# A change to a kernel

A Trainium2 kernel in Tile. Each change is traced through the code before it is run; then its result is given, and at the end why.

## The inputs

From the reference program:

~~~python
D_MODEL = 1024
BATCH = 1
SEQ = 1024
DEPTH = 1
CHUNK = 64
Q_BLOCK = 128
HEAD_DIM = 64
FOX_HEADS = 8
SB_HEADS = 8
FOX_WIDTH = FOX_HEADS * HEAD_DIM
SB_WIDTH = SB_HEADS * HEAD_DIM
MIX_WIDTH = FOX_WIDTH + SB_WIDTH
IN_SPLITS = (FOX_WIDTH, FOX_WIDTH, FOX_WIDTH, FOX_WIDTH, FOX_HEADS,
             SB_WIDTH, SB_WIDTH, SB_WIDTH, SB_WIDTH)
IN_WIDTH = 4 * FOX_WIDTH + FOX_HEADS + 4 * SB_WIDTH
DEEPNORM_ALPHA = (2.0 * DEPTH) ** 0.25
DEEPNORM_BETA = (8.0 * DEPTH) ** -0.25
LN_EPS = 1e-5
kernel_name = "hybrid_fox_stickbreaking_deepnorm_adaln"
_drawn_inputs = setup_inputs
def setup_inputs(seed: int = 0) -> dict:
    key = jax.random.key(seed)
    ks = jax.random.split(key, 16)
    x = jax.random.normal(ks[0], (BATCH, SEQ, D_MODEL), jnp.float32)
    c = jax.random.normal(ks[1], (BATCH, D_MODEL), jnp.float32)
    w_ada = jax.random.normal(ks[2], (DEPTH, D_MODEL, 3 * D_MODEL), jnp.float32) * (0.5 * D_MODEL ** -0.5)
    b_ada = 0.02 * jax.random.normal(ks[3], (DEPTH, 3 * D_MODEL), jnp.float32)
    col_scale = []
    for idx, w in enumerate(IN_SPLITS):
        is_value = idx in (2, 6)
        col_scale.append(jnp.full((w,), DEEPNORM_BETA if is_value else 1.0, jnp.float32))
    col_scale = jnp.concatenate(col_scale)
    w_in = jax.random.normal(ks[4], (DEPTH, D_MODEL, IN_WIDTH), jnp.float32) * (D_MODEL ** -0.5) * col_scale
    b_f = 2.0 + 0.5 * jax.random.normal(ks[5], (DEPTH, FOX_HEADS), jnp.float32)
    w_out = jax.random.normal(ks[6], (DEPTH, MIX_WIDTH, D_MODEL), jnp.float32) * (MIX_WIDTH ** -0.5) * DEEPNORM_BETA
    ln_g = 1.0 + 0.02 * jax.random.normal(ks[7], (DEPTH, D_MODEL), jnp.float32)
    ln_b = 0.02 * jax.random.normal(ks[8], (DEPTH, D_MODEL), jnp.float32)
    return {"x": x, "c": c, "w_ada": w_ada, "b_ada": b_ada, "w_in": w_in, "b_f": b_f,
            "w_out": w_out, "ln_g": ln_g, "ln_b": ln_b}
def setup_inputs(seed=0):
    import zlib
    import numpy as np
    out = dict(_drawn_inputs(seed))
    spreads = {}
    factors = {'b_ada': 8.0, 'b_f': 64.0, 'ln_g': 8.19, 'ln_b': 8.56}
    for name, (base, spread) in spreads.items():
        noise = np.random.default_rng([zlib.crc32(name.encode()), seed]).standard_normal(out[name].shape)
        drawn = base * np.exp(spread * noise) if base else spread * noise
        out[name] = __import__('jax').numpy.asarray(drawn.astype(out[name].dtype))
    for name, factor in factors.items():
        out[name] = (out[name] * factor).astype(out[name].dtype)
    return out
~~~

## The kernel

This version passes the check below.

~~~python
from contextlib import ExitStack
import concourse.bass as bass
import concourse.tile as tile
from concourse import mybir
from concourse.masks import make_identity
from concourse._compat import with_exitstack
F32 = mybir.dt.float32
F32R = mybir.dt.float32r
AF = mybir.ActivationFunctionType
ALU = mybir.AluOpType
P = 128
SEQ = 1024
D = 1024
NB = 8
NPAIR = 8
HD = 64
EPS = 1e-5
ALPHA = 2.0 ** 0.25
SCALE = HD ** -0.5
MASKED = -1.0e30
BIG = 3.0e38
@with_exitstack
def tile_hybrid_layer(
    ctx: ExitStack,
    tc: tile.TileContext,
    x: bass.AP,
    c_t: bass.AP,
    b_ss: bass.AP,
    b_gate: bass.AP,
    w_ss: bass.AP,
    w_gate: bass.AP,
    w_qkg: bass.AP,
    w_vf: bass.AP,
    w_v: bass.AP,
    b_f: bass.AP,
    w_out: bass.AP,
    ln_g: bass.AP,
    ln_b: bass.AP,
    out: bass.AP,
):
    nc = tc.nc
    cp = ctx.enter_context(tc.tile_pool(name="const", bufs=1))
    sb = ctx.enter_context(tc.tile_pool(name="sb", bufs=1))
    ps = ctx.enter_context(tc.tile_pool(name="ps", bufs=1, space=bass.MemoryType.PSUM))
    dr = ctx.enter_context(tc.tile_pool(name="dr", bufs=1, space=bass.MemoryType.DRAM))
    def big(tag, bufs, name, dt=F32, shape=None):
        return sb.tile(shape or [P, 1024], dt, tag=tag, bufs=bufs, name=name)
    def att_tile(name, dt=F32):
        return big("att", 6, name, dt)
    def pt_tile(name, dt=F32R, shape=None):
        return big("pt", 3, name, dt, shape or [P, 2, 1024])
    def acc_tile(name):
        return ps.tile([P, 512], F32, tag="acc", bufs=2, name=name)
    def pv_tile(name, which=0):
        return ps.tile([P, 512], F32, tag=f"pv{which}", bufs=1, name=name)
    def t_tile(name):
        return ps.tile([P, 512], F32, tag="T", bufs=2, name=name)
    def s_tile(name):
        return ps.tile([P, 2, 512], F32, tag="S", bufs=1, name=name)
    RING = 5
    WARM = (4, 1, 1, 0, 0)
    NORM_ON = {6: nc.vector, 7: nc.vector}
    FLOG = 4
    FROW = 8
    GATE = 10
    SPACE = 5
    BEHIND = 1
    def after(*instructions):
        stack = ExitStack()
        for i in instructions:
            stack.enter_context(tc.issue_after(i.ins))
        return stack
    ident = cp.tile([P, P], F32, tag="ident", name="ident")
    make_identity(nc, ident)
    causal = cp.tile([P, P], F32, tag="causal", name="causal")
    nc.gpsimd.memset(causal, 0.0)
    nc.gpsimd.affine_select(out=causal, in_=causal, pattern=[[-1, P]], base=0,
                            channel_multiplier=1, compare_op=ALU.is_ge, fill=MASKED)
    ones = cp.tile([P, 1], F32, tag="ones", name="ones")
    nc.gpsimd.memset(ones, 1.0)
    half = cp.tile([P, 1], F32R, tag="half", name="half")
    nc.gpsimd.memset(half.bitcast(F32), 0.5)
    qz = [[cp.tile([P, P], F32R, tag=f"qz{h}{b}", name=f"qz{h}{b}") for b in range(2)] for h in range(2)]
    for h in range(2):
        for t in qz[h]:
            nc.gpsimd.memset(t.bitcast(F32), 0.0)
    gate = cp.tile([P, D], F32, tag="gate", name="gate")
    mhalf = cp.tile([P, 1], F32, tag="mhalf", name="mhalf")
    nc.gpsimd.memset(mhalf, -0.5)
    y_dr = dr.tile([NPAIR, P, SEQ], F32, tag="y_dr", name="y_dr")
    wo_dr = dr.tile([2, NPAIR, P, D], F32, tag="wo_dr", name="wo_dr")
    f_dr = dr.tile([8, SEQ], F32, tag="f_dr", name="f_dr")
    def raw_tile(name):
        return sb.tile([P, 528], F32, tag="wraw", bufs=2, name=name)
    def ring_w(key):
        return [sb.tile([P, 528], F32R, tag=tag, bufs=RING, name=f"{tag}_{key}") for tag in ("whi", "wlo")]
    def fetch_w(key, src, n, scale=None, home=None):
        raw = raw_tile(f"raw_{key}")[:, :n]
        nc.sync.dma_start(raw, src)
        if scale is not None:
            nc.gpsimd.tensor_tensor(raw, raw, scale, op=ALU.mult)
        hi, lo = home or ring_w(key)
        nc.gpsimd.tensor_scalar(hi[:, :n], raw, 1.0, 1.0, op0=ALU.mult, op1=ALU.mult)
        nc.gpsimd.tensor_tensor(lo[:, :n], raw, hi.bitcast(F32)[:, :n], op=ALU.subtract)
        return hi, lo
    def fetch_half(p, m, h):
        return fetch_w(f"{p}_{m}_{h}", w_qkg[p, m, h], 512)
    def fetch_m(p, m):
        return [fetch_half(p, m, h) for h in range(2)]
    E = mybir.EngineType
    pe_order = tc.manual_schedule(engines={E.PE})
    pe_order.__enter__()
    start_order = tc.manual_schedule(engines={E.SP})
    start_order.__enter__()
    c_sb = cp.tile([P, NB], F32, tag="c_sb", name="c_sb")
    xt, wss_sb, late_x = [], [], []
    def load_x(t):
        if t == 6:
            late_x.append(pt_tile("x_67", F32))
        xi = att_tile(f"x_{t}") if t < 6 else late_x[0][:, t - 6, :]
        nc.sync.dma_start(xi, x[t * P:(t + 1) * P, :])
        xt.append(xi)
    def load_ss(kb):
        t = sb.tile([P, 2, D], F32, tag="v", bufs=3, name=f"wss_{kb}")
        for a in ((0, 1), (1, 2)) if kb < 6 else ((0, 2),):
            nc.sync.dma_start(t[:, a[0]:a[1], :], w_ss[kb, :, a[0]:a[1], :])
        wss_sb.append(t)
    bss_sb = cp.tile([P, NB, 2], F32, tag="bss", name="bss_sb")
    nc.scalar.dma_start(c_sb, c_t)
    nc.scalar.dma_start(bss_sb, b_ss)
    for t in range(2):
        load_x(t)
    nc.gpsimd.tensor_scalar_add(bss_sb[:, :, 0], bss_sb[:, :, 0], 1.0)
    cm = cp.tile([P, NB], F32, tag="cm", name="cm")
    sc = cp.tile([P, NB], F32, tag="sc", name="sc")
    nc.scalar.activation(cm, c_sb, AF.Sigmoid)
    nc.gpsimd.tensor_tensor(sc, cm, c_sb, op=ALU.mult)
    sc_all = s_tile("sc_all")
    def busy(n, acc):
        for _ in range(n):
            nc.tensor.matmul(acc.rearrange("p (a b) -> p a b", a=4), ident,
                             ident.rearrange("p (a b) -> p a b", a=1).to_broadcast([P, 4, P]),
                             start=True, stop=True)
    busy(WARM[0], sc_all[:, 0, :])
    for kt in range(NB):
        nc.tensor.matmul(sc_all[:, kt // 4, kt % 4 * P:][:, :P], sc[:, kt:kt + 1].to_broadcast([P, P]), ident,
                         start=True, stop=True)
    powed = [None]
    def ln_finish(st, name):
        mv = sb.tile([P, 2], F32, tag="mv", bufs=3, name=f"mv_{name}")
        nc.vector.bn_aggr(mv, st)
        rs = sb.tile([P, 2], F32, tag="rs", bufs=3, name=f"rs_{name}")
        nc.gpsimd.tensor_scalar_add(rs[:, 0:1], mv[:, 1:2], EPS)
        powed[0] = nc.gpsimd.tensor_tensor(rs[:, 0:1], rs[:, 0:1], mhalf, op=ALU.pow)
        return mv, rs
    def ln_stats(src, name):
        st = sb.tile([P, 3, 6], F32, tag="st", bufs=3, name=f"st_{name}")[:, :2, :]
        nc.vector.bn_stats(st[:, 0, :], src[:, 0:512])
        nc.vector.bn_stats(st[:, 1, :], src[:, 512:1024])
        return ln_finish(st, name)
    u_hi = [big(f"u{kb}", 1, f"uh_{kb}", F32R) for kb in range(NB)]
    u_lo = [big(f"v{kb}", 1, f"ul_{kb}", F32R) for kb in range(NB)]
    modc = cp.tile([P, NB, 2], F32, tag="modc", name="modc")
    norm = {}
    def norm_stats(t):
        mv, rs = norm[t] = ln_stats(xt[t], f"a{t}")
        if t not in NORM_ON:
            nc.gpsimd.tensor_scalar(rs[:, 1:2], mv[:, 0:1], rs[:, 0:1], -1.0, op0=ALU.mult, op1=ALU.mult)
    def norm_x(t, a=0, b=D):
        mv, rs = norm[t]
        xs = xt[t][:, a:b]
        if t in NORM_ON:
            return NORM_ON[t].tensor_scalar(xs, xs, mv[:, 0:1], rs[:, 0:1], op0=ALU.subtract, op1=ALU.mult)
        return nc.scalar.activation(xs, xs, AF.Identity, scale=rs[:, 0:1], bias=rs[:, 1:2])
    turn_of = []
    def in_turn(make, *args):
        with after(*turn_of):
            turn_of[:] = [make(*args)]
        return turn_of[0]
    def mod_part(kb, i):
        w = wss_sb[kb][:, i, :].rearrange("p (a b) -> p a b", a=2)
        return nc.vector.tensor_tensor_reduce(out=w, in0=sc_all, in1=w, op0=ALU.mult, op1=ALU.add, scale=1.0,
                                              scalar=bss_sb[:, kb, i:i + 1], accum_out=modc[:, kb, i:i + 1])
    def mod_terms(kb, parts=(0, 1)):
        for i in parts:
            in_turn(mod_part, kb, i)
    xT = {}
    def u_turn(kb, a=0, b=512, tp=None, tiles=None):
        tp = xT[kb, a] = tp or t_tile(f"xT_{kb}_{a}")
        for t in tiles or range(a // P, b // P):
            nc.tensor.transpose(tp[:, t * P - a:t * P - a + P], xt[t][:, kb * P:(kb + 1) * P], ident)
    def u_round(kb, a=0, b=512):
        full = xT[kb, a][:, :b - a]
        nc.scalar.activation(u_hi[kb][:, a:b], full, AF.Identity, scale=modc[:, kb, 0:1], bias=modc[:, kb, 1:2])
        return nc.scalar.activation(full, full, AF.Identity, scale=modc[:, kb, 0:1], bias=modc[:, kb, 1:2])
    def u_split(kb):
        full = raw_tile(f"u_full_{kb}")[:, :512]
        psum = xT.pop((kb, 0))[:, :512]
        s, b = (modc[:, kb, i:i + 1] for i in range(2))
        nc.scalar.activation(u_hi[kb][:, :512], psum, AF.Identity, scale=s, bias=b)
        last = nc.scalar.activation(full, psum, AF.Identity, scale=s, bias=b)
        nc.gpsimd.tensor_tensor(u_lo[kb][:, :512], full, u_hi[kb].bitcast(F32)[:, :512], op=ALU.subtract)
        return last
    def u_rest(kb, a=0, b=512):
        return nc.vector.tensor_tensor(u_lo[kb][:, a:b], xT.pop((kb, a))[:, :b - a],
                                       u_hi[kb].bitcast(F32)[:, a:b], op=ALU.subtract)
    def evac_q(p, ch, acc, qst, heads):
        s = slice(ch * 512, ch * 512 + 512)
        for h in heads:
            r = slice(h * HD, h * HD + HD)
            o = slice((1 - h) * HD, (1 - h) * HD + HD)
            nc.scalar.activation(qst[h][r, s], acc[r, :], AF.Copy, scale=SCALE)
            nc.vector.scalar_tensor_tensor(qst[h][o, s], acc[r, :], SCALE, qst[h].bitcast(F32)[r, s],
                                           op0=ALU.mult, op1=ALU.subtract)
    def evac_k(p, ch, acc, kst, klo, heads):
        s = slice(ch * 512, ch * 512 + 512)
        for h in heads:
            r = slice(h * HD, h * HD + HD)
            o = slice((1 - h) * HD, (1 - h) * HD + HD)
            first = nc.scalar.copy(kst[h][r, s], acc[r, :])
            if ch == 1 and p in (2, 4, 6):
                key_casts[:] = [first]
            kf = kst[h].bitcast(F32)
            nc.sync.dma_start(kf[o, s], kf[r, s])
            last = nc.vector.tensor_tensor(klo[r, s], acc[r, :], kf[r, s], op=ALU.subtract)
        return first, last
    def evac_g(p, ch, acc, sg):
        s = slice(ch * 512, ch * 512 + 512)
        nc.scalar.activation(sg[:, s], acc, AF.Tanh, scale=0.5)
        nc.vector.scalar_tensor_tensor(sg[:, s], sg[:, s], 1.0, acc, op0=ALU.add, op1=ALU.mult)
    def m_step(acc, tiles, kt, ch):
        hi, lo = tiles[kt // 4]
        c = slice((kt % 4) * P, (kt % 4) * P + P)
        s = slice(ch * 512, ch * 512 + 512)
        nc.tensor.matmul(acc, hi[:, c], u_hi[kt][:, s], start=(kt == 0), stop=False)
        nc.tensor.matmul(acc, hi[:, c], u_lo[kt][:, s], start=False, stop=False)
        nc.tensor.matmul(acc, lo[:, c], u_hi[kt][:, s], start=False, stop=(kt == NB - 1))
    qst, kst, klo, sgt, vt = {}, {}, {}, {}, {}
    key_casts = []
    def make_q(p):
        qst[p] = [big("q", 4, f"q_{p}_{h}", F32R) for h in range(2)]
    def make_k(p):
        kst[p] = [big("k", 4, f"k_{p}_{h}", F32R) for h in range(2)]
        klo[p] = big("kl", 2, f"kl_{p}", F32R)
    def make_g(p):
        sgt[p] = big("sg", 2, f"sg_{p}")
    def evac_m(p, m, ch, acc, heads=(0, 1)):
        if m == 0:
            evac_q(p, ch, acc, qst[p], heads)
        elif m == 1:
            return evac_k(p, ch, acc, kst[p], klo[p], heads)
        else:
            evac_g(p, ch, acc, sgt[p])
    def gen_m(p, m):
        tiles = fetch_m(p, m)
        yield
        (make_q, make_k, make_g)[m](p)
        for ch in ((1, 0) if m == 2 and p >= 4 else (0, 1)):
            acc = acc_tile(f"m_{p}_{m}_{ch}")
            for kt in range(NB):
                m_step(acc, tiles, kt, ch)
                if kt == NB - 1:
                    evac_m(p, m, ch, acc)
                if kt % 2 == 1:
                    yield
    fsb = cp.tile([P, 8, NB], F32, tag="fsb", name="fsb")
    flf = cp.tile([P, 1 + 8 * NB], F32, tag="flf", name="flf")
    nc.gpsimd.memset(flf[:, 0:1], 0.0)
    later = cp.tile([P, 8, NB], F32, tag="later", name="later")
    nc.gpsimd.memset(later, 1.0)
    nc.gpsimd.memset(later[:, :, 0:1], 0.0)
    def make_v(g):
        for p in (2 * g, 2 * g + 1):
            vt[p] = sb.tile([P, NB, 256], F32R, tag="v", bufs=3, name=f"v_{p}")
    def v_tile(g, t, acc, quarters):
        n = 264 if g == 1 else 256
        ts_ = slice(t * P, (t + 1) * P)
        for kt in range(NB):
            hi, lo = quarters[kt // 2]
            s = slice((kt % 2) * n, (kt % 2) * n + n)
            nc.tensor.matmul(acc[:, :n], u_hi[kt][:, ts_], hi[:, s], start=(kt == 0), stop=False)
            nc.tensor.matmul(acc[:, :n], u_lo[kt][:, ts_], hi[:, s], start=False, stop=False)
            nc.tensor.matmul(acc[:, :n], u_hi[kt][:, ts_], lo[:, s], start=False, stop=(kt == NB - 1))
            if kt == 3:
                yield
        for i in range(2):
            v4 = vt[2 * g + i].rearrange("p t (x c) -> p t x c", c=HD)
            a4 = acc[:, i * P:(i + 1) * P].rearrange("p (x c) -> p x c", c=HD)
            nc.scalar.copy(v4[:, t, 0::3, :], a4)
            nc.vector.tensor_tensor(v4[:, t, 1:3, :], a4, v4.bitcast(F32)[:, t, 0::3, :],
                                    op=ALU.subtract)
        if g == 1:
            nc.vector.tensor_tensor(fsb[:, :, t], acc[:, 256:264], bf_sb, op=ALU.add)
        yield
    def gen_v(g, quarters=None, tiles=range(NB)):
        n = 264 if g == 1 else 256
        if quarters is None:
            quarters = []
            for h in range(4):
                src = w_vf[h] if g == 1 else w_v[g - (g > 1), h]
                quarters.append(fetch_w(f"v{g}_{h}", src, 2 * n))
        yield
        if g:
            make_v(g)
        for t in tiles:
            yield from v_tile(g, t, acc_tile(f"v_{g}_{t}"), quarters)
    def gen_forget():
        ff = fsb.rearrange("p h t -> p (h t)")
        ab = cp.tile([P, 64], F32, tag="fab", name="fab")
        lf = flf[:, 1:]
        nc.vector.scalar_tensor_tensor(ab, ff, -1.0, ff, op0=ALU.mult, op1=ALU.max)
        nc.scalar.activation(ab, ab, AF.Exp, scale=-1.0)
        nc.scalar.activation(ab, ab, AF.Ln, bias=1.0)
        for _ in range(FLOG):
            yield
        with after(*lows):
            nc.vector.scalar_tensor_tensor(lf, ff, 0.0, ab, op0=ALU.min, op1=ALU.subtract)
        pre = ff
        nc.vector.tensor_tensor_scan(pre, flf[:, 0:64], later.rearrange("p h t -> p (h t)"), initial=0.0,
                                     op0=ALU.add, op1=ALU.mult)
        for _ in range(FROW):
            yield
        scratch = att_tile("fscratch")
        tri, fr = scratch[:, :P], scratch[:64, P:2 * P]
        nc.gpsimd.memset(tri, 1.0)
        nc.gpsimd.affine_select(out=tri, in_=tri, pattern=[[1, P]], base=0,
                                channel_multiplier=-1, compare_op=ALU.is_ge, fill=0.0)
        fp = t_tile("fcum")[:, :64]
        nc.tensor.matmul(fp, tri, lf, start=True, stop=False)
        nc.tensor.matmul(fp, ones.to_broadcast([P, P]), pre, start=False, stop=True)
        fc = cp.tile([P, 64], F32, tag="fab", name="fc")
        nc.scalar.activation(fc, fp, AF.Copy, scale=-1.0)
        yield
        ft = t_tile("frow")[:64, :P]
        nc.tensor.transpose(ft, fc, ident)
        nc.scalar.copy(fr, ft)
        nc.sync.dma_start(f_dr.rearrange("h (t p) -> (h t) p", p=P), fr)
        yield
    fb = {}
    def load_fb(hh):
        fb[hh] = att_tile(f"fb_{hh}")
        nc.scalar.dma_start(fb[hh], f_dr[hh:hh + 1, :].to_broadcast([P, SEQ]))
    st_w, st_pt = {}, {}
    zq = {}
    turn = [0, 0]
    def att_query(u):
        p, h, i = u
        zq[u] = z = qz[h][turn[h] % 2]
        turn[h] += 1
        r = slice(h * HD, h * HD + HD)
        nc.scalar.copy(z[r, :], qst[p][h].bitcast(F32)[r, i * P:i * P + P])
    masks, scaled, lows = [], [], []
    def att_causal(u):
        p, h, i = u
        if p >= 4:
            if not masks:
                masks.append(pv_tile("causal_ps", 1)[:, :P])
                nc.vector.tensor_copy(masks[0], causal)
            f = fb[2 * (p - 4) + h]
            dg = slice(i * P, i * P + P)
            nc.vector.tensor_tensor(f[:, dg], f[:, dg], masks[0], op=ALU.add)
    def att_scores(u, following):
        p, h, i = u
        z = zq.pop(u)
        ke = (i + 1) * P
        ns = 1 if ke <= 512 else 2
        w = ke // ns
        qs = slice(i * P, i * P + P)
        if p >= 4:
            f = fb[2 * (p - 4) + h]
        S = s_tile(f"S_{p}_{h}_{i}")
        for s in range(ns):
            ks = slice(s * w, s * w + w)
            nc.tensor.matmul(S[:, s, :w], qst[p][h][:, qs], kst[p][h][:, ks], start=True, stop=False)
            nc.tensor.matmul(S[:, s, :w], z, klo[p][:, ks], start=False, stop=True)
        v3 = lambda a: a[:, :ke].rearrange("p (a b) -> p a b", a=ns)
        if p >= 4:
            a = att_tile(f"a_{p}_{h}_{i}")
            nm = sb.tile([P, 1], F32, tag="nm", bufs=4, name=f"nm_{p}_{h}_{i}")
            l = sb.tile([P, 1], F32, tag="l", bufs=4, name=f"l_{p}_{h}_{i}")
            with after(*lows):
                nc.vector.tensor_tensor_reduce(out=v3(a), in0=S[:, :ns, :w], in1=v3(f),
                                               op0=ALU.add, op1=ALU.min, scale=-1.0, scalar=BIG,
                                               accum_out=nm)
            if following:
                att_causal(following)
            nc.scalar.activation(a[:, :ke], a[:, :ke], AF.Exp, scale=-1.0, bias=nm, accum_out=l)
            nc.vector.reciprocal(l, l)
            scaled[:] = [*scaled[-3:],
                         nc.gpsimd.tensor_scalar(a[:, :ke], a[:, :ke], l, 1.0, op0=ALU.mult, op1=ALU.mult)]
            st_w[u] = a
        else:
            kp = att_tile(f"kp_{p}_{h}_{i}")
            be = att_tile(f"be_{p}_{h}_{i}")
            with after(*key_casts):
                nc.scalar.activation(v3(kp), S[:, :ns, :w], AF.Sigmoid, scale=-1.0)
            key_casts.clear()
            last_act = nc.scalar.activation(v3(be), S[:, :ns, :w], AF.Sigmoid)
            lo = max(ke - 512, 0)
            rv = kp[:, lo:ke][:, ::-1]
            last_dve = nc.vector.tensor_tensor_scan(rv, rv, floor[:, :ke - lo], initial=0.0,
                                                    op0=ALU.mult, op1=ALU.max)
            if lo:
                rv = kp[:, :lo][:, ::-1]
                last_dve = nc.vector.tensor_tensor_scan(rv, rv, floor[:, P:P + 1].to_broadcast([P, lo]),
                                                        initial=kp[:, lo:lo + 1], op0=ALU.mult, op1=ALU.max)
            nc.gpsimd.tensor_tensor(be[:, :ke - 1], be[:, :ke - 1], kp[:, 1:ke], op=ALU.mult)
            nc.gpsimd.memset(be[:, ke - 1:ke], 0.0)
            st_w[u] = be
            return last_act, last_dve
    def att_transpose(u, between=()):
        p, h, i = u
        a = st_w.pop(u)
        j, qo = i // 2, (i % 2) * P
        for g in range((i // 4) + 1):
            n = min(4, i + 1 - 4 * g)
            if (p, h, j, g) not in st_pt:
                st_pt[p, h, j, g] = pt_tile(f"pt_{p}_{h}_{j}_{g}", F32R, [P, 2, 4, 256])
            hi, lo = (st_pt[p, h, j, g][:, x] for x in range(2))
            tp = t_tile(f"T_{p}_{h}_{i}_{g}")
            for b in range(n):
                kb = 4 * g + b
                nc.tensor.transpose(tp[:, b * P:(b + 1) * P], a[:, kb * P:(kb + 1) * P], ident)
            t3 = tp[:, :n * P].rearrange("p (a b) -> p a b", a=n)
            nc.scalar.copy(hi[:, :n, qo:qo + P], t3)
            lows[:] = [nc.vector.tensor_tensor(lo[:, :n, qo:qo + P], t3, hi.bitcast(F32)[:, :n, qo:qo + P],
                                               op=ALU.subtract)]
            while between:
                att_pv(*between.pop(0))
    y_last = []
    def att_pv(p, h, j):
        acc = pv_tile(f"pv_{p}_{h}_{j}")
        last = 2 * j + 1
        acc2 = acc.rearrange("p (a b) -> p a b", a=2)
        for kb in range(last + 1):
            pt = st_pt[p, h, j, kb // 4][:, :, kb % 4]
            q0 = P if kb == last else 0
            nc.tensor.matmul(acc2[:, :, q0:], vt[p][:, kb, h * P:(h + 1) * P], pt[:, :, q0:],
                             start=(kb == 0), stop=(kb == last))
        r = slice(h * HD, h * HD + HD)
        o = slice((1 - h) * HD, (1 - h) * HD + HD)
        qs = slice(j * 256, j * 256 + 256)
        ty = sb.tile([P, 512], F32, tag="ty", bufs=2, name=f"ty_{p}_{h}_{j}")
        tm, yt = ty[:, :256], ty[:, 256:]
        nc.scalar.copy(tm[r, :], acc[o, :256])
        nc.vector.tensor_tensor(yt[r, :], acc[r, :256], tm[r, :], op=ALU.add)
        nc.vector.tensor_tensor(yt[r, :], acc[r, 256:], yt[r, :], op=ALU.add)
        nc.gpsimd.tensor_tensor(yt[r, :], yt[r, :], sgt[p][r, qs], op=ALU.mult)
        if p == NPAIR - 1:
            if not y_last:
                y_last.extend([big("sg", 2, "y7h", F32R), big("kl", 2, "y7l", F32R)])
            yh, yl = y_last
            nc.scalar.copy(yh[r, qs], yt[r, :])
            nc.gpsimd.tensor_tensor(yl[r, qs], yt[r, :], yh.bitcast(F32)[r, qs], op=ALU.subtract)
        else:
            nc.sync.dma_start(y_dr[p, r, qs], yt[r, :])
    def chain(gens):
        for g in gens:
            yield from g
    def beside(main, side):
        for x_ in main:
            next(side, None)
            yield
        for _ in side:
            pass
    START = ((0, 0), (0, 1), (0, 2), (1, 0), (1, 1))
    NW = 4
    xt_early = t_tile("xT_early")
    acc0 = [t_tile("st_q0"), acc_tile("st_k0"), acc_tile("st_g0"), pv_tile("st_q1"), pv_tile("st_k1", 1)]
    raw_w, split, split_at, used, early_w = {}, {}, {}, [0], []
    raws = []
    def start_raw(n):
        if used[0] % 2 == 0:
            raws.append(big("qk"[len(raws) // 4], 4, f"raws_{len(raws)}"))
        a = used[0] % 2 * 512
        used[0] += n
        return raws[-1][:, a:a + n * 512]
    def load_w4(kb, n=1):
        raw = start_raw(n).rearrange("p (m c) -> p m c", m=NW)
        src = w_qkg.rearrange("p m h k c -> (p m) h k c")[0:NW, kb // 4, :, kb % 4 * P:(kb % 4 + n) * P]
        nc.sync.dma_start(raw, src.rearrange("m k c -> k m c"))
        for d in range(n):
            raw_w["k", kb + d] = raw[:, :, d * P:(d + 1) * P]
    def load_w1(h, raw=None):
        raw = start_raw(1) if raw is None else raw
        nc.sync.dma_start(raw, w_qkg[START[NW][0], START[NW][1], h])
        raw_w["h", h] = raw.rearrange("p (m c) -> p m c", m=4)
    def start_split(key):
        if key[0] == "h" or key[1] < 3:
            hi, lo = ring_w("st" + key[0] + str(key[1]))
        else:
            if key[1] == 3:
                early_w.append(pt_tile("hw_34"))
            elif key[1] == 5:
                early_w.append(pt_tile("hw_56"))
            home = (early_w[-1][:, (key[1] - 3) % 2, :] if key[1] < 7 else big("sg", 2, "hw_7", F32R))
            hi, lo = home[:, :512], home[:, 512:]
        split[key] = hi, lo
        h3, l3 = (t[:, :512].rearrange("p (m c) -> p m c", m=4) for t in (hi, lo))
        split_at[key] = (nc.scalar.copy(h3, raw_w[key]),
                         nc.gpsimd.tensor_tensor(l3, raw_w[key], h3.bitcast(F32), op=ALU.subtract))
    def start_steps(ns, accs, kb, a=0, b=512, parts=(0, 1), ends=None):
        first, last = ends or (kb == 0, kb == NB - 1)
        s = slice(a, b)
        w = {}
        for n in ns:
            hi, lo = split[("k", kb) if n < NW else ("h", kb // 4)]
            at = n if n < NW else kb % 4
            w[n] = hi[:, at * P:at * P + P], lo[:, at * P:at * P + P]
        if 0 in parts:
            for i in range(2):
                for n in ns:
                    nc.tensor.matmul(accs[n], w[n][i], u_hi[kb][:, s], start=(first and i == 0), stop=False)
        if 1 in parts:
            for n in ns:
                nc.tensor.matmul(accs[n], w[n][0], u_lo[kb][:, s], start=False, stop=last)
    for t in range(2, 4):
        load_x(t)
    load_ss(0)
    load_w4(0)
    load_ss(1)
    load_w4(1)
    load_w1(0)
    load_ss(2)
    load_w4(2)
    load_ss(3)
    load_w4(3)
    load_w1(1)
    for t in range(4):
        norm_stats(t)
        if t:
            norm_x(t - 1)
    FIRST = 256
    norm_x(3, 0, FIRST)
    mod_terms(0)
    for t in range(4):
        u_turn(0, tp=xt_early, tiles=(t,))
        u_turn(1, tp=acc0[NW], tiles=(t,))
        busy(WARM[1 + t], acc0[NW - 1])
    start_split(("k", 0))
    rounded = u_split(0)
    mod_terms(1)
    with after(rounded):
        norm_x(3, FIRST, D)
    with after(rounded):
        start_split(("k", 1))
    load_ss(4)
    load_w4(4, 2)
    for p in range(2):
        make_q(p)
        make_k(p)
    ALL = range(NW + 1)
    v0_w, v0_raw = {}, {}
    spare = big("sg", 2, "v0_w2", F32R)
    v0_home = {2: (spare[:, :512], spare[:, 512:]),
               3: [sb.tile([P, 512], F32R, tag="ty", bufs=2, name=f"v0_w3_{x}") for x in range(2)]}
    def v0_load(n):
        if n == 0:
            home = sb.tile([P, 4, 512], F32R, tag="v", bufs=3, name="v0_home")
            v0_home.update({m: (home[:, 2 * m], home[:, 2 * m + 1]) for m in range(2)})
        v0_raw[n] = start_raw(1)
        nc.sync.dma_start(v0_raw[n], w_v[0, n])
    def v0_split(n):
        hi, lo = v0_w[n] = v0_home[n]
        nc.scalar.copy(hi, v0_raw[n])
        nc.gpsimd.tensor_tensor(lo, v0_raw[n], hi.bitcast(F32), op=ALU.subtract)
    for kb in range(NB):
        last = kb == NB - 1
        if last:
            start_steps(ALL[:2], acc0, kb)
            for n in range(2):
                evac_m(*START[n], 0, acc0[n])
            start_steps(ALL[2:], acc0, kb)
            break
        start_steps(ALL[:4], acc0, kb, parts=(0,))
        if kb == 0:
            u_turn(2, tp=xt_early)
        elif kb > 1:
            u_turn(kb + 1, tp=xt_early)
        with after(split_at["k", kb + 1][0]):
            rounded = u_split(kb + 1) if kb == 0 else u_round(kb + 1)
        if kb == 0:
            with after(rounded):
                start_split(("h", 0))
            mod_terms(2)
        else:
            parts = range(2 if kb + 2 < NB else 0)
            mod_terms(kb + 2, parts[:1])
            rest = in_turn(u_rest, kb + 1)
            mod_terms(kb + 2, parts[1:])
        if kb == 0:
            start_steps(ALL[:4], acc0, kb, parts=(1,))
        elif kb == 1:
            start_steps(ALL[:4], acc0, kb, parts=(1,))
            for k in range(2):
                start_steps(ALL[4:], acc0, k)
        else:
            start_steps(ALL[4:], acc0, kb, parts=(0,))
            start_steps(ALL, acc0, kb, parts=(1,))
        if kb + 2 < NB:
            start_split(("k", kb + 2))
        if kb == 2:
            start_split(("h", 1))
        if kb + 5 < NB:
            load_ss(kb + 5)
            if kb == 0:
                load_w4(6, 2)
        if kb == 2:
            for n in range(2):
                v0_load(n)
            load_x(4)
            for n in range(2, 4):
                v0_load(n)
            for t in range(5, NB):
                load_x(t)
        if kb == 5:
            with after(*split_at["k", NB - 1]):
                for n in range(4):
                    v0_split(n)
            norm_stats(4)
            norm_stats(5)
            norm_x(4)
            norm_x(5)
        if kb == 6:
            with after(rest):
                for t in (6, 7):
                    norm_stats(t)
                    norm_x(t)
            make_v(0)
    wg = {}
    def load_gate(kt):
        wg[kt] = att_tile(f"wg_{kt}")
        nc.sync.dma_start(wg[kt], w_gate[kt])
    def gate_term(kt, h):
        s = slice(h * 512, h * 512 + 512)
        if kt == 0:
            nc.vector.tensor_scalar(gate[:, s], wg[kt][:, s], sc[:, 0:1], None, op0=ALU.mult)
        else:
            nc.vector.scalar_tensor_tensor(gate[:, s], wg[kt][:, s], sc[:, kt:kt + 1], gate[:, s],
                                           op0=ALU.mult, op1=ALU.add)
    def gen_gate():
        b = att_tile("bg")
        nc.sync.dma_start(b, b_gate.to_broadcast([P, D]))
        for _ in range(GATE):
            yield
        parts = []
        for h in range(2):
            s = slice(h * 512, h * 512 + 512)
            hi, lo = (t[:, :512] for t in ring_w(f"gate_{h}"))
            nc.gpsimd.tensor_scalar(hi, gate[:, s], 1.0, 1.0, op0=ALU.mult, op1=ALU.mult)
            nc.gpsimd.tensor_tensor(lo, gate[:, s], hi.bitcast(F32), op=ALU.subtract)
            parts.append((hi, lo))
            for _ in range(2):
                yield
        for h in range(2):
            s = slice(h * 512, h * 512 + 512)
            gp = t_tile(f"gate_{h}")
            for i, part in enumerate(parts[h]):
                nc.tensor.matmul(gp, half.to_broadcast([P, P]), part, start=(i == 0), stop=(i == 1))
            nc.vector.scalar_tensor_tensor(gate[:, s], b[:, s], 0.5, gp, op0=ALU.mult, op1=ALU.add)
            yield
    def late_round(kb):
        u_turn(kb, 512, 1024)
        return u_round(kb, 512, 1024), u_rest(kb, 512, 1024)
    make_g(0)
    late_acc = s_tile("st_late")
    def v_first(t, acc):
        for _ in v_tile(0, t, acc, v0_w):
            pass
    v_first(0, late_acc[:, 0, :])
    v_first(1, t_tile("v_0_1"))
    for kt in range(4):
        load_gate(kt)
    v_first(2, late_acc[:, 1, :])
    with after(*late_round(0)):
        evac_m(*START[2], 0, acc0[2])
    rounded = late_round(1)
    v_first(3, acc_tile("v_0_3"))
    acc1 = [late_acc[:, 0, :], late_acc[:, 1, :], acc_tile("st_g0b")]
    evacs = [(3, 0), (3, 1), (4, 0), (4, 1)]
    for kb in range(NB):
        if kb + 2 < NB:
            rounded = late_round(kb + 2)
        start_steps(range(3), acc1, kb, 512, 1024)
        if kb < NB - 1:
            with after(rounded[1]):
                gate_term(kb, 0)
                gate_term(kb, 1)
        if kb < 4:
            load_gate(kb + 4)
        if kb < len(evacs):
            n, h = evacs[kb]
            with after(*rounded):
                evac_m(*START[n], 0, acc0[n], (h,))
    v0_w.update((n, fetch_w(f"v0_{n}b", w_v[0, n], 512)) for n in (2, 3))
    held = att_tile("st_held")
    first = nc.scalar.copy(held[:, :512], acc1[0])
    last = nc.vector.tensor_copy(held[:, 512:], acc1[1])
    with after(first, last):
        evac_m(*START[2], 1, acc1[2])
    with after(last):
        gate_term(NB - 1, 0)
        gate_term(NB - 1, 1)
    floor = pv_tile("floor", 1)
    nc.vector.memset(floor[:, P:], 0.0)
    nc.vector.tensor_copy(floor[:, :P], ident[:, ::-1])
    def gen_rest():
        accs = {n: acc_tile(f"st_{n}b") for n in (3, 4)}
        order_of = {3: (3, 4, 5, 6, 7, 0, 1, 2), 4: range(NB)}
        for n in (3, 4):
            for j, kb in enumerate(order_of[n]):
                start_steps((n,), accs, kb, 512, 1024, ends=(j == 0, j == NB - 1))
                if j == NB - 1:
                    evac_m(*START[n], 1, accs[n])
                if j % 2:
                    yield
    bf_sb = cp.tile([P, 8], F32, tag="bf", name="bf_sb")
    nc.sync.dma_start(bf_sb, b_f.to_broadcast([P, 8]))
    start_order.__exit__(None, None, None)
    wo = {}
    def load_wo(pr):
        hi = big(f"u{pr}", 1, f"woh_{pr}", F32R)
        lo = big(f"v{pr}", 1, f"wol_{pr}", F32R)
        nc.sync.dma_start(hi.bitcast(F32), wo_dr[0, pr])
        nc.sync.dma_start(lo.bitcast(F32), wo_dr[1, pr])
        wo[pr] = (hi, lo)
    def gen_split_out():
        for pr in range(NPAIR):
            for h in range(2):
                s = slice(h * 512, h * 512 + 512)
                with after(*scaled[BEHIND:BEHIND + 1]):
                    hi, lo = fetch_w(f"o{pr}_{h}", w_out[pr * P:(pr + 1) * P, s], 512, gate[:, s])
                nc.sync.dma_start(wo_dr[0, pr, :, s], hi.bitcast(F32)[:, :512])
                nc.sync.dma_start(wo_dr[1, pr, :, s], lo.bitcast(F32)[:, :512])
                for _ in range(SPACE):
                    yield
    lgb = {}
    def load_ln():
        lgb[0] = sb.tile([P, 2, D], F32, tag="v", bufs=3, name="lngb")
        nc.sync.dma_start(lgb[0][:, 0, :], ln_g.to_broadcast([P, D]))
        nc.sync.dma_start(lgb[0][:, 1, :], ln_b.to_broadcast([P, D]))
    y_t = {}
    def load_y(t):
        ts_ = slice(t * P, (t + 1) * P)
        for p0, n in ((0, 4), (4, 3)):
            raw = raw_tile(f"yr_{t}_{p0}")[:, :n * P]
            nc.sync.dma_start(raw.rearrange("p (a q) -> p a q", q=P),
                              y_dr[p0:p0 + n, :, ts_].rearrange("a p q -> p a q"))
            hi, lo = y_t[t, p0 // 4] = ring_w(f"y_{t}_{p0}")
            nc.gpsimd.tensor_scalar(hi[:, :n * P], raw, 1.0, 1.0, op0=ALU.mult, op1=ALU.mult)
            nc.gpsimd.tensor_tensor(lo[:, :n * P], raw, hi.bitcast(F32)[:, :n * P], op=ALU.subtract)
    o_acc = {}
    OUT_ORDER = (6, 7, 4, 5, 2, 3, 0, 1)
    def groups(t):
        return ((0, 512), (512, 832), (832, 1024)) if t == OUT_ORDER[-1] else ((0, 512), (512, 1024))
    def o_step(t, h, pr):
        if pr == 0:
            o_acc[t, h] = (t_tile if h == 2 else acc_tile)(f"o_{t}_{h}")
        acc = o_acc[t, h]
        if pr == NPAIR - 1:
            yh, yl = (v[:, t * P:(t + 1) * P] for v in y_last)
        else:
            yh, yl = (v[:, pr % 4 * P:][:, :P] for v in y_t[t, pr // 4])
        hi, lo = wo[pr]
        s = slice(*groups(t)[h])
        acc = acc[:, :s.stop - s.start]
        nc.tensor.matmul(acc, yh, hi[:, s], start=(pr == 0), stop=False)
        nc.tensor.matmul(acc, yl, hi[:, s], start=False, stop=False)
        nc.tensor.matmul(acc, yh, lo[:, s], start=False, stop=(pr == NPAIR - 1))
    res = {}
    def o_half(t, h):
        ts_ = slice(t * P, (t + 1) * P)
        s = slice(*groups(t)[h])
        ng = len(groups(t))
        if h == 0:
            xr = big("k", 4, f"xr_{t}")
            nc.sync.dma_start(xr, x[ts_, :])
            res[t] = (att_tile(f"r_{t}"), xr, sb.tile([P, 3, 6], F32, tag="st", bufs=3, name=f"st_b{t}")[:, :ng, :])
        r, xr, st = res[t]
        last = t == OUT_ORDER[-1]
        acc = o_acc[t, h][:, :s.stop - s.start]
        to = acc if last else r[:, s]
        nc.vector.scalar_tensor_tensor(to, xr[:, s], ALPHA, acc, op0=ALU.mult, op1=ALU.add)
        nc.vector.bn_stats(st[:, h, :], to)
        if h == ng - 1:
            mv, rs = ln_finish(st, f"b{t}")
            cuts = [slice(*g) for g in groups(t)]
            mid = [o_acc[t, j][:, :c.stop - c.start] if last else r[:, c] for j, c in enumerate(cuts)]
            def first(j):
                nc.vector.scalar_tensor_tensor(mid[j], mid[j], mv[:, 0:1], lgb[0][:, 0, cuts[j]],
                                               op0=ALU.subtract, op1=ALU.mult)
            def second(j):
                nc.vector.scalar_tensor_tensor(r[:, cuts[j]], mid[j], rs[:, 0:1], lgb[0][:, 1, cuts[j]],
                                               op0=ALU.mult, op1=ALU.add)
                (nc.scalar if j == 2 else nc.sync).dma_start(out[ts_, cuts[j]], r[:, cuts[j]])
            if not last:
                for j in range(2):
                    first(j)
                    second(j)
                return
            for j in (1, 0, 2):
                first(j)
            c = cuts[1]
            nc.scalar.activation(r[:, c], mid[1], AF.Copy, scale=rs[:, 0:1])
            nc.gpsimd.tensor_tensor(r[:, c], r[:, c], lgb[0][:, 1, c], op=ALU.add)
            nc.sync.dma_start(out[ts_, c], r[:, c])
            for j in (0, 2):
                second(j)
    def gen_out_first(t):
        for h in range(2):
            for pr in range(NPAIR - 1):
                o_step(t, h, pr)
                yield
    def gen_out_last(t):
        for h in range(2):
            o_step(t, h, NPAIR - 1)
            o_half(t, h)
            yield
    def gen_out(t):
        for h in range(len(groups(t))):
            for pr in range(NPAIR):
                o_step(t, h, pr)
                if pr == NPAIR - 1:
                    o_half(t, h)
                yield
    def gen_last_g(p):
        tiles = fetch_m(p, 2)
        yield
        make_g(p)
        accs = [acc_tile(f"m_{p}_2_{ch}") for ch in range(2)]
        for kt in range(NB):
            for ch in (1, 0):
                m_step(accs[ch], tiles, kt, ch)
            if kt == NB - 1:
                for ch in (1, 0):
                    evac_m(p, 2, ch, accs[ch])
            load_wo(kt)
            yield
    fillers = chain([
        beside(chain([gen_rest(), gen_v(0, v0_w, range(4, NB)), gen_m(1, 2)]), gen_gate()),
        gen_m(2, 0), gen_m(2, 1), gen_v(1),
        beside(chain([gen_m(2, 2), gen_m(3, 0), gen_m(3, 1), gen_m(3, 2)]), gen_forget()),
        gen_m(4, 0), gen_m(4, 1), gen_v(2),
        beside(chain([gen_m(4, 2), gen_m(5, 0), gen_m(5, 1), gen_m(5, 2),
                      gen_m(6, 0), gen_m(6, 1), gen_v(3), gen_m(6, 2),
                      gen_m(7, 0), gen_m(7, 1)]), gen_split_out()),
        gen_last_g(7),
    ])
    FILL = (26, 36, 34, 34, 36, 36, 29, 8)
    LEAD = 2
    LAG = 2
    W0 = 100.0
    OUT0 = 4
    TAIL = (2, 2, 2, 2, 2, 2, 4, 4, 4, 4, 8)
    G7 = 6
    HELD = {4: (1, 1), 5: (0, 0), 6: (1, 0), 10: (0, 1)}
    FIRST_UNITS = 5
    YLOAD = (6, 9, 12, 14, 16)
    done = [0]
    def fill(want):
        while done[0] < want:
            done[0] += 1
            next(fillers, None)
    def order(p):
        if p == 0:
            return [(p, h, i + d) for i in (0, 4) for h in range(2) for d in range(4)]
        if p < 4:
            return [(p, h, i) for h in range(2) for i in range(NB)]
        if p < NPAIR - 1:
            return [(p, h, i) for h in range(2) for i in reversed(range(NB))]
        return [(p, h, i + d) for i in reversed(range(0, NB, 2)) for h in range(2) for d in (1, 0)]
    units = [u for p in range(NPAIR) for u in order(p)]
    want = [0.0]
    for p in range(NPAIR):
        size = [W0 + u[2] + 1 for u in order(p)]
        if p == 0:
            size[:FIRST_UNITS] = [1.5 * w for w in size[:FIRST_UNITS]]
        if p == NPAIR - 1:
            size = [1] * G7 + [0] * (16 - G7)
        for w in size:
            for _ in range(2):
                want.append(want[-1] + FILL[p] * w / (2 * sum(size)))
    want += [want[-1]] * 16
    seen = set()
    ready = []
    LAST = 16 * (NPAIR - 1)
    tail = chain([gen_out_first(6), gen_out_last(6)] + [gen_out(t) for t in OUT_ORDER[1:]])
    fill(2)
    for k in range(len(units) + LAG + 1):
        if k < len(units):
            if k == 16 * 4 - 1:
                load_fb(0)
                load_fb(1)
            if k == 0:
                att_query(units[0])
            issued = att_scores(units[k], units[k + 1] if k + 1 < len(units) else None)
            if k == 16 * 4 - 1:
                att_causal(units[k + 1])
            if k in HELD:
                m, h = HELD[k]
                with after(*issued):
                    evac_m(0, m, 1, held[:, m * 512:(m + 1) * 512], (h,))
            if k + 1 < len(units):
                att_query(units[k + 1])
            p, h, i = units[k]
            if 4 <= p < NPAIR - 1 and i == 0:
                load_fb(2 * (p - 4) + h + 2)
        fill(want[2 * k + LEAD + 1])
        if LAG <= k < len(units) + LAG:
            u = units[k - LAG]
            att_transpose(u, ready)
            seen.add(u)
            if (u[0], u[1], u[2] ^ 1) in seen:
                ready.append((u[0], u[1], u[2] // 2))
        while k >= len(units) + LAG and ready:
            att_pv(*ready.pop(0))
        fill(want[2 * k + LEAD + 2])
        if k >= LAST + OUT0:
            for _ in range(TAIL[min(k - LAST - OUT0, len(TAIL) - 1)]):
                next(tail, None)
        if k == LAST:
            load_y(6)
            load_ln()
        for i, d in enumerate(YLOAD):
            if k == LAST + d:
                load_y(OUT_ORDER[i + 1])
    for t in OUT_ORDER[1 + len(YLOAD):]:
        load_y(t)
    for _ in tail:
        pass
    pe_order.__exit__(None, None, None)
_OUTS = [((1024, 1024), 'float32')]
def _layout(i):
    import numpy as np
    w_ada, b_ada, w_in, w_out = (np.asarray(i[k])[0] for k in ('w_ada', 'b_ada', 'w_in', 'w_out'))
    a = {}
    a['x'] = np.asarray(i['x'])[0]
    a['c_t'] = np.asarray(i['c']).reshape(8, 128).T
    a['b_ss'] = np.stack([b_ada[1024:2048].reshape(8, 128), b_ada[:1024].reshape(8, 128)], 2).transpose(1, 0, 2)
    a['b_gate'] = b_ada[None, 2048:]
    ss = np.stack([w_ada[:, 1024:2048], w_ada[:, :1024]], 0).reshape(2, 1024, 8, 128)
    a['w_ss'] = ss.transpose(2, 3, 0, 1)
    a['w_gate'] = w_ada[:, 2048:].reshape(8, 128, 1024)
    base = {'q': (2056, 0), 'k': (2568, 512), 'v': (3080, 1024), 'g': (3592, 1536)}
    def cols(n, p):
        o = base[n][p // 4] + (p % 4) * 128
        return w_in[:, o:o + 128]
    m = np.stack([np.stack([cols(n, p) for n in 'qkg'], 0) for p in range(8)], 0)
    a['w_qkg'] = m.reshape(8, 3, 2, 4, 128, 128).transpose(0, 1, 2, 4, 3, 5).reshape(8, 3, 2, 128, 512)
    def quarter(w):
        n = w.shape[1]
        return w.reshape(4, 2, 128, n).transpose(0, 2, 1, 3).reshape(4, 128, 2 * n)
    v = [np.concatenate([cols('v', 2 * g), cols('v', 2 * g + 1)], 1) for g in range(4)]
    a['w_vf'] = quarter(np.concatenate([v[1], w_in[:, 2048:2056]], 1))
    a['w_v'] = np.stack([quarter(v[g]) for g in (0, 2, 3)], 0)
    a['b_f'] = np.asarray(i['b_f'])
    a['w_out'] = np.concatenate([w_out[512:], w_out[:512]], 0)
    a['ln_g'] = np.asarray(i['ln_g'])
    a['ln_b'] = np.asarray(i['ln_b'])
    return a
def kernel(**inputs):
    import numpy as _np
    import concourse.bacc as _bacc
    import concourse.tile as _tile
    from concourse import mybir as _mybir
    from concourse.bass_utils import run_bass_kernel_spmd as _run
    nc = _bacc.Bacc("TRN2", target_bir_lowering=False, num_devices=1, dynamic_dma_scratch_size=2048)
    arrays, args = {}, []
    for name, v in _layout(inputs).items():
        a = _np.ascontiguousarray(v)
        arrays[f"in_{name}_dram"] = a
        args.append(nc.dram_tensor(f"in_{name}_dram", a.shape, _mybir.dt.from_np(a.dtype), kind="ExternalInput").ap())
    for i, (shape, dtype) in enumerate(_OUTS):
        dt = _mybir.dt.from_np(_np.dtype(dtype))
        args.append(nc.dram_tensor(f"out_{i}_dram", shape, dt, kind="ExternalOutput").ap())
    with _tile.TileContext(nc, schedule_with_timeline_sim=True) as tc:
        tile_hybrid_layer(tc, *args)
    r = _run(nc, [arrays], core_ids=[0])
    return r.results[0]["out_0_dram"].reshape(1, 1024, 1024)
~~~

## The check

Each version is built for the chip and then run in the instruction-level simulator with its race detector on. The run must end, and the outputs must be finite and agree with the reference within bounds. A version can fail by a data race, a semaphore race, a deadlock, NaN or inf, wrong values, a read of memory that it has not written, or a refusal by the build. The simulator fills memory that was never written with NaN and refuses most reads of bytes that still belong to an earlier tile. Tile gives a tile its slot at its first write; tiles of one tag take their slots in the order in which the code first writes them, while other ready work may be reordered; a deadlock over slots is found when the kernel is built.

## Change 1, to the kernel above

~~~diff
--- before.py
+++ after.py
@@ -827,14 +827,14 @@
         tiles = fetch_m(p, 2)
         yield
         make_g(p)
-        accs = [acc_tile(f"m_{p}_2_{ch}") for ch in range(2)]
-        for kt in range(NB):
-            for ch in (1, 0):
+        accs = {ch: acc_tile(f"m_{p}_2_{ch}") for ch in (1, 0)}
+        for n in range(NB):
+            for kt, ch in ([(0, 1 - n), (1, 1 - n)] if n < 2 else [(n, 1), (n, 0)]):
                 m_step(accs[ch], tiles, kt, ch)
-            if kt == NB - 1:
+            if n == NB - 1:
                 for ch in (1, 0):
                     evac_m(p, 2, ch, accs[ch])
-            load_wo(kt)
+            load_wo(n)
             yield
     fillers = chain([
         beside(chain([gen_rest(), gen_v(0, v0_w, range(4, NB)), gen_m(1, 2)]), gen_gate()),
@@ -887,6 +887,14 @@
     tail = chain([gen_out_first(6), gen_out_last(6)] + [gen_out(t) for t in OUT_ORDER[1:]])
     fill(2)
     for k in range(len(units) + LAG + 1):
+        if LAG <= k < len(units) + LAG:
+            u = units[k - LAG]
+            att_transpose(u, ready)
+            seen.add(u)
+            if (u[0], u[1], u[2] ^ 1) in seen:
+                ready.append((u[0], u[1], u[2] // 2))
+        while k >= len(units) + LAG and ready:
+            att_pv(*ready.pop(0))
         if k < len(units):
             if k == 16 * 4 - 1:
                 load_fb(0)
@@ -905,15 +913,6 @@
             p, h, i = units[k]
             if 4 <= p < NPAIR - 1 and i == 0:
                 load_fb(2 * (p - 4) + h + 2)
-        fill(want[2 * k + LEAD + 1])
-        if LAG <= k < len(units) + LAG:
-            u = units[k - LAG]
-            att_transpose(u, ready)
-            seen.add(u)
-            if (u[0], u[1], u[2] ^ 1) in seen:
-                ready.append((u[0], u[1], u[2] // 2))
-        while k >= len(units) + LAG and ready:
-            att_pv(*ready.pop(0))
         fill(want[2 * k + LEAD + 2])
         if k >= LAST + OUT0:
             for _ in range(TAIL[min(k - LAST - OUT0, len(TAIL) - 1)]):
~~~

### Trace

1. The hunks, in order.
 - `gen_last_g`: `accs` becomes a dict made in order 1, 0 (tag `acc`, 2 banks). Trip n=0 runs (kt 0, ch 1) and (1, 1); n=1 runs (0, 0) and (1, 0); later trips run both chunks of kt=n. `evac_m` and `load_wo` go by n (tags `sg`, `u0..7`, `v0..7`).
 - Main loop, added block: `att_transpose(units[k-2])`, the `ready` bookkeeping and the draining `att_pv` now lead trip k (tags `T`, `pt`, `pv0`, `ty`, and for p=7 also `sg` and `kl`).
 - Main loop, removed block: the same block goes from its old place, together with `fill(want[2 * k + LEAD + 1])`. Only `fill(want[2 * k + LEAD + 2])` remains, after the scores.

2. Accumulation in `gen_last_g`. ch 1 gets kt 0, 1, 2..7 and ch 0 gets 0, 1, 2..7. `start=(kt == 0)` opens each accumulator once and `stop` comes at kt=7. The two accumulators are separate banks, so neither start clears the other's written-bits. The products are complete.

3. Does `load_wo(0)` at n=0 overwrite `u_hi[0]` before (kt 0, ch 0) reads it at n=1? `big(f"u{pr}", 1, ...)` has one slot. A tile's release depends on all its accessors, the later matmuls included, so the `woh_0` DMA waits for them. Those matmuls need only the split weights, `u_hi`, `u_lo` and an `acc` bank; none needs `woh_0`, whose first reader is in `tail`. No cycle appears. `load_wo(1)` follows the last reads of u1 in code.

4. Moved transposes: do the slots still turn over? The transpose of unit k-2 needs scores k-2, which are earlier in PE order. The `att` tile of k-2 loses its last reader sooner, so the six slots are under less pressure. The transposes and `att_pv` calls keep their mutual order, so `pt` (3) and `pv0` (1) turn over as before. `after(*lows)` now names the low part of k-2, whose PE source precedes scores k; no cycle.

5. What else did the removed `fill` place before `att_pv`? `att_pv` reads filler products: `vt[p]` and `sgt[p]`. The filler steps total:
 - 26 (8+9+9), then 35 (9+9+17), 36, and 35 (9+9+17)
 - 98 for the block beside `gen_split_out`
 - That makes 230, plus 9 for `gen_last_g` = 239, which matches the sum of `FILL`.

 So call 231 is the fetch, call 232 is n=0, and call 239 is n=7, the only one that runs `evac_m(p, 2, ch, ...)` for p=7.

6. Early trips. For p=0, `att_pv(0, 0, 2)` comes at k=12 and needs v tiles 4 and 5, finished by filler call 13. After k=11, `want[26]` is about 22. That is enough.

7. The p=7 end. `want[224]` = 231, and with `G7 = 6` each half-unit adds 8/12. After k=115, `want[2*115+4]` = `want[234]` = 231 + 6.67 = 237.67, so `done` = 238 and n=6 is the last trip run. `make_g(7)` has made the `sg_7` object, but nothing has written it.

8. When is the first `att_pv` of p=7? `order(7)` starts (7,0,7), (7,0,6), which are units 112 and 113. They are transposed at k=114 and 115, and `ready` receives (7,0,3) at k=115. At k=116, `att_transpose(units[114], ready)` pops it through `while between`. `att_pv(7, 0, 3)` then issues `nc.gpsimd.tensor_tensor(yt[r, :], yt[r, :], sgt[p][r, qs], op=ALU.mult)` with qs = 768:1024.

9. Was that write earlier before the change? At k=116 the removed `fill(want[235])`, with 238.33, ran call 239 ahead of the transpose. `evac_g` thus wrote both chunks of `sg_7` first. Now call 239 runs through `fill(want[236])`, later in trip 116, after the multiply is traced. Dependencies follow code order, so the Tanh write becomes a write after this read. Nothing under the name `sg_7` supplies the gate. The next pair, (7,1,3), is used at k=118 and is safe.

10. Remaining places. `y_last`, `load_y(6)` at k=112 (its data comes from `att_pv(6, 1, 3)` at k=108), and the tail from k=116 keep their order, since tail steps still follow transposes and fills. By the tail at k=116 every `wo[pr]` exists. The closing pv (7,1,0) still comes at k=130 before that trip's tail steps.

11. Weighing. The reordered k-tiles, the one-slot `wo` loads and the `att` slots close. The read of `sg_7` before its first write is certain, because it is fixed by trace order and counts rather than timing. It concerns a tile without written bytes, and perhaps without a slot. Any NaN or wrong gate in the output would only follow from it. The forecast is a rejected read of memory never written.

Verdict before the run: it reads memory that it has not written, or goes out of bounds (chance of passing: 3 in 100).

### Result

The version read memory that it had not written, or went out of bounds.

~~~text
RuntimeError: Attempt to read data for sbuf tensor sg_7_6501 (id: 799) accessed memory that's potentially conflicting with
  - sg_6_5843 (line 47, id: 707)
~~~

## Trying a fix

Steps 8 and 9 found it: `sg_7_6501` is the gate `att_pv(7, 0, 3)` multiplies before call 239 writes it; the bytes conflict with `sg_6_5843`. Call 239 must run by the end of k=115; `G7 = 5` supplies that and leaves the moved block and single fill intact.

~~~diff
--- before.py
+++ after.py
@@ -853,5 +853,5 @@
     OUT0 = 4
     TAIL = (2, 2, 2, 2, 2, 2, 4, 4, 4, 4, 8)
-    G7 = 6
+    G7 = 5
     HELD = {4: (1, 1), 5: (0, 0), 6: (1, 0), 10: (0, 1)}
     FIRST_UNITS = 5
~~~

Each half-unit of p=7 now adds 8/10, so `want[234]` is 231 + 8 = 239, and the fill closing k=115 runs call 239 even if rounding leaves it slightly under. Both chunks of `sg_7` are then written before `att_pv(7, 0, 3)` at k=116. Rounding above 239 only draws from exhausted fillers. The remaining risk is a second fault around `load_wo` and the reordered k-tiles, whose slots appear to close. Chance of passing: 90 in 100.

The patched version passed the check.

The run confirms that making the gate's filler call by the end of k=115 removes the refused read; the patched version was not run on a chip. It cures the order: the write now comes first in the code, so the multiply depends on it. The moved block and the single `fill` stay; the last eight filler calls are spread over five trips in place of six, with no spare call. Raising the last entry of `FILL` to 10 would also do by count, at 239.33, untried.

## Why change 1 failed

By the check's text, a tile gets its slot at its first write, and most reads of bytes still belonging to an earlier tile are refused. A write later in the code cannot supply an earlier read.

Before the change, `fill(want[2 * k + LEAD + 1])` ahead of the transposes made the last filler call in time.

A chip would be harmed too: the multiply would take whatever bytes lay there as the gate. Not run.

The trace in hindsight. The forecast was right. Steps 7 to 9 decided it, and their numbers recount.
Step 10 is false of `y_last` where it says that these places "keep their order". `y7h` shares tag `sg`, and its first write in `att_pv(7, 0, 3)` now precedes the first write of `sg_7` in the code; before the change it followed it. The same late call causes both, and the patch puts this order back as well.
Step 11's "perhaps without a slot" fits the message, which puts the read on an earlier tile's bytes. The message does not name the reader; the multiply is likely from the order in the code, and the patched version's pass bears it out.
That pass also settles, for the simulator, the doubts on the reordered k-tiles and `load_wo` in steps 2 and 3 and the moved transposes in step 4.

To carry over. When a consumer is moved ahead of a paced `fill`, count the generator calls made before its first use of each filler product, especially one written only in the generator's last call.
